# A change to a kernel

A Trainium2 kernel in Tile for eight cores. Each change is traced through the code before it is run; then its result is given, and at the end why.

## The inputs

From the reference program:

~~~python
D_MODEL = 1024
BATCH = 1
SEQ = 512
DEPTH = 2
GRID_W = 64
CTX_LEN = 256
E_CONV = 768
CONV_WIDTH = 31
E_FOURIER = 512
FOURIER_GROUPS = 4
E_REC = 768
REC_HEADS = 6
REC_KEY = E_REC // REC_HEADS
REC_VAL = E_REC // REC_HEADS
CHUNK = 32
N_BRANCH = 3
EPS = 1e-6
K_MAX = 1.0 - 1e-6
_SPLIT_SIZES = (E_CONV, E_CONV, E_CONV,
                E_FOURIER, E_FOURIER,
                E_REC, E_REC, E_REC, E_REC, E_REC,
                N_BRANCH * D_MODEL)
D_IN = 3 * E_CONV + 2 * E_FOURIER + 5 * E_REC + N_BRANCH * D_MODEL
kernel_name = "hybrid_conv_fourier_hgrn2_dit_block"
_drawn_inputs = setup_float32
def setup_float32(seed: int = 0) -> dict:
    key = jax.random.key(0)
    ks = jax.random.split(key, 24)
    def nrm(k, shape, scale):
        return jax.random.normal(k, shape, jnp.float32) * scale
    return {
        "x": nrm(ks[0], (BATCH, SEQ, D_MODEL), 1.0),
        "c": nrm(ks[1], (BATCH, D_MODEL), 1.0),
        "ctx": nrm(ks[2], (BATCH, CTX_LEN, D_MODEL), 1.0),
        "c_ctx": nrm(ks[3], (D_MODEL,), 1.0),
        "w_ada": nrm(ks[4], (DEPTH, D_MODEL, 3 * D_MODEL), 0.5 * D_MODEL ** -0.5),
        "b_ada": nrm(ks[5], (DEPTH, 3 * D_MODEL), 0.02),
        "norm_g": 1.0 + nrm(ks[6], (DEPTH, D_MODEL), 0.02),
        "w_in": nrm(ks[7], (DEPTH, D_MODEL, D_IN), D_MODEL ** -0.5),
        "conv_w": nrm(ks[8], (DEPTH, CONV_WIDTH, 1, E_CONV), CONV_WIDTH ** -0.5),
        "conv_b": nrm(ks[9], (DEPTH, E_CONV), 0.02),
        "conv_ln_g": 1.0 + nrm(ks[10], (DEPTH, E_CONV), 0.02),
        "conv_ln_b": nrm(ks[11], (DEPTH, E_CONV), 0.02),
        "rec_lb": nrm(ks[12], (2, DEPTH, E_REC), 0.5),
        "rec_norm_g": 1.0 + nrm(ks[13], (DEPTH, E_REC), 0.02),
        "w_pa": nrm(ks[14], (DEPTH, E_CONV, D_MODEL), E_CONV ** -0.5),
        "w_pb": nrm(ks[15], (DEPTH, E_FOURIER, D_MODEL), E_FOURIER ** -0.5),
        "w_pc": nrm(ks[16], (DEPTH, E_REC, D_MODEL), E_REC ** -0.5),
        "w_out": nrm(ks[17], (DEPTH, D_MODEL, D_MODEL), D_MODEL ** -0.5),
        "final_g": 1.0 + nrm(ks[18], (D_MODEL,), 0.02),
    }
def setup_float32(seed=0):
    import zlib
    import numpy as np
    out = dict(_drawn_inputs(seed))
    spreads = {}
    factors = {'ctx': 8.0,
     'c_ctx': 8.0,
     'b_ada': 3.797,
     'norm_g': 7.487,
     'conv_b': 8.0,
     'conv_ln_g': 21.452,
     'conv_ln_b': 23.277,
     'rec_lb': 2.737,
     'rec_norm_g': 8.0,
     'final_g': 8.497}
    for name, (base, spread) in spreads.items():
        noise = np.random.default_rng([zlib.crc32(name.encode()), seed]).standard_normal(out[name].shape)
        drawn = base * np.exp(spread * noise) if base else spread * noise
        out[name] = __import__('jax').numpy.asarray(drawn.astype(out[name].dtype))
    for name, factor in factors.items():
        out[name] = (out[name] * factor).astype(out[name].dtype)
    return out
def setup_inputs():
    return {k: jnp.asarray(v).astype(jnp.bfloat16) for k, v in setup_float32(0).items()}
~~~

## The kernel

This version passes the check below. Parts that the changes do not touch are left out, as marked.

~~~python
import math
import ml_dtypes
import numpy as np
import concourse.bass as bass
from concourse import mybir
FP = mybir.dt.float32
BF = mybir.dt.bfloat16
U16 = mybir.dt.uint16
AF = mybir.ActivationFunctionType
OP = mybir.AluOpType
GROUPS = [list(range(8))]
EPS = 1e-6
LN_FMIN = float(math.log(1.0 - float(np.float32(1.0 - 1e-6))))
NEG_LN_KMAX = float(-math.log(float(np.float32(1.0 - 1e-6))))
A_VAL, A_GATE, A_Z, B_U, B_Z, Q_, FF, FB, I_, C_Z, GATES = (
# ... lines 16 to 24 left out
def _tables():
# ... lines 26 to 42 left out
    t5 = np.stack([c5, -s5]).astype(bf)
# ... lines 44 to 57 left out
def kernel(tc, ins, outs):
    nc = tc.nc
    V, S, G, T = nc.vector, nc.scalar, nc.gpsimd, nc.tensor
    tab = {k: nc.inline_tensor(v, name="cst_" + k) for k, v in _tables().items()}
    pid = nc.partition_id()
    head = pid % 6
    grp = pid // 2
    par = pid % 2
    from contextlib import ExitStack
    with ExitStack() as es:
        cp = es.enter_context(tc.sbuf_pool(name="cp", bufs=1))
        wp = es.enter_context(tc.sbuf_pool(name="wp", bufs=1))
        s0p = tc.sbuf_pool(name="s0p", bufs=1)
        su = s0p.__enter__()
        ps = es.enter_context(tc.psum_pool(name="ps", bufs=1))
        def P_mm(dt=FP):
            return ps.tile([128, 1024 if dt == FP else 2048], dt, tag="mm", bufs=2, name="mm")
        def P_rc(dt=FP):
            return ps.tile([128, 1024 if dt == FP else 2048], dt, tag="rc", bufs=2, name="rc")
        def gather(dst, src, nm, pat, ns=5000):
            with tc.collective(replica_groups=GROUPS, shared_outs=[dst], sems=1, stream=nm) as cc:
                (recv,) = cc.sems
                inc = cc.remote_dma_broadcast_einops(dst, src, remote_sem=recv, repeat=pat)
                cc.wait_inc(recv, inc, acquire=[dst], expected_ns=ns)
# ... lines 82 to 89 left out
        wada = [su.tile([128, 8, 384], BF, name="wada0", tag="wada0"),
                wp.tile([128, 8, 384], BF, name="wada1", tag="w_pc")]
# ... lines 92 to 100 left out
        eps_t = cp.tile([128, 1], FP, name="eps_t")
# ... lines 102 to 109 left out
        V.scalar_tensor_tensor(cs2[:], cth[:], 1.0, cT[:], OP.add, OP.mult)
        csl = cp.tile([128, 8, 2], BF, name="csl")
        V.tensor_scalar(csl[:].rearrange("p k v -> p v k"), cs2[:].rearrange("p (v k) -> p v k", v=2), 0.5, None, OP.mult)
        prA_p = P_rc(BF)
        T.transpose(prA_p[:, 0:32], prmA[:], ident[0:32, 0:32])
        prA = cp.tile([128, 32], FP, name="prA")
        V.tensor_copy(prA[:], prA_p[:, 0:32])
        modT = [cp.tile([128, 8, 6], FP, name=f"modT{l}") for l in range(2)]
        def do_mod(l):
            mp = P_rc()
            for o in range(3):
                for k in range(8):
                    T.matmul(mp[:, 2 * o:2 * o + 2], lhsT=wada[l][:, k, 128 * o:128 * o + 128], rhs=csl[:, k, :],
                             start=(k == 0), stop=(k == 7), skip_group_check=True)
            ms_ = cp.tile([128, 6], FP, name=f"modsh{l}")
            V.tensor_tensor(ms_[:].rearrange("p (o v) -> p o v", v=2), mp[:, 0:6].rearrange("p (o v) -> p o v", v=2),
                            prA[:, 3 * l:3 * l + 3].unsqueeze(2).to_broadcast([128, 3, 2]), OP.add)
            gather(modT[l][:], ms_[:], f"mod{l}", "R p f -> S p R f")
        def mod_vecs(l):
            mv = modT[l][:].rearrange("p r (o v) -> p (r o) v", v=2)
            g = cp.tile([128, 8, 2], FP, name=f"g{l}")
            V.scalar_tensor_tensor(g[:], mv[:, 8:16, :], 1.0,
                                   prA[:, 6 + 8 * l:14 + 8 * l].unsqueeze(2).to_broadcast([128, 8, 2]), OP.add, OP.mult)
            return g, mv[:, 0:8, :], mv[:, 16:24, :]
        do_mod(0)
        xp_ = P_mm(BF)
        for k in range(8):
            T.transpose(xp_[:, 96 * k:96 * k + 96], xo[:, 128 * k:128 * k + 128], ident[0:96, 0:96])
        xpv = xp_[:, 0:768].rearrange("p (k t) -> p k t", t=96)
# ... lines 139 to 145 stand in the diff
                for j in range(n):
                    T.matmul(mp[:, 0:96], lhsT=ones_m[:], rhs=t[:, j, :], start=(i == 0 and j == 0),
                             stop=(i == len(sqs) - 1 and j == n - 1))
            return mp
        sq0 = su.tile([128, 8, 96], BF, tag="sq0", name="sq0")
        S.activation(sq0[:, 0:4], xT[:, 0:4], AF.Square)
        V.tensor_tensor(sq0[:, 4:8], xT[:, 4:8], xT[:, 4:8], OP.mult)
        ms0 = mean_square([(sq0, 8)])
        rs0 = su.tile([128, 96], FP, name="rs0")
        with tc.issue_after(last_tanh.ins if hasattr(last_tanh, "ins") else last_tanh):
# ... lines 156 to 186 stand in the diff
        prm = su.tile([128, 128], BF, name="prm")
        V.memset(prm[:], 0.0)
        nc.sync.dma_start(out=prm[0:62, 0:96], in_=ins["conv_w"][:, :, 0, :].rearrange("l w c -> (l w) c"))
        nc.sync.dma_start(out=prm[62:64, 0:96], in_=ins["conv_b"][:, :])
        nc.sync.dma_start(out=prm[64:80, 0:96], in_=ins["conv_ln_g"][:, :].rearrange("l (k p) -> (l k) p", p=96))
        nc.sync.dma_start(out=prm[80:96, 0:96], in_=ins["conv_ln_b"][:, :].rearrange("l (k p) -> (l k) p", p=96))
        nc.sync.dma_start(out=prm[96:100, :], in_=ins["rec_lb"].rearrange("d l c -> (d l) c")[:, bass.ds(head * 128, 128)])
        nc.sync.dma_start(out=prm[100:102, :], in_=ins["rec_norm_g"][:, bass.ds(head * 128, 128)])
        prmT_p = P_rc(BF)
# ... lines 196 to 201 stand in the diff
        identf = cp.tile([128, 128], FP, name="identf")
        with tc.issue_after(getattr(dq, "ins", dq)):
            load_win(0, win, slice(3, 6))
            nc.sync.dma_start(out=mask[:], in_=tab["mask"][:, :, :].rearrange("d s t -> s d t"))
            nc.sync.dma_start(out=te[:], in_=tab["te"][bass.ds(par, 1), :, :].rearrange("o e f -> (o e) f"))
            nc.sync.dma_start(out=wada[1][:], in_=ins["w_ada"][1].rearrange("(k p) n -> p k n", p=128))
            nc.sync.dma_start(out=identf[:], in_=tab["identf"][:, :])
        def load_mix(l, after=None):
            pa = wp.tile([96, 8, 1024], BF, tag="w_pa", name=f"w_pa{l}")
            pb = wp.tile([128, 8, 1024], BF, tag="w_pb", name=f"w_pb{l}")
            pc = wp.tile([128, 6, 1024], BF, tag="w_pc", name=f"w_pc{l}")
            if after is not None:
                for t in (pa, pb, pc):
                    V.tensor_copy(t[0:1, 0, 0:1], after)
            nc.sync.dma_start(out=pb[0:64], in_=ins["w_pb"][l].rearrange("(k p) n -> p k n", p=64))
            nc.sync.dma_start(out=pa[:], in_=ins["w_pa"][l].rearrange("(k p) n -> p k n", p=96))
            nc.sync.dma_start(out=pc[:], in_=ins["w_pc"][l].rearrange("(k p) n -> p k n", p=128))
            return pa, pb, pc
        ones_ln = cp.tile([96, 96], BF, name="ones_ln")
        V.memset(ones_ln[:], 1.0)
        ones_r = cp.tile([128, 128], BF, name="ones_r")
        V.memset(ones_r[:], 1.0 / 128.0)
        rmask = cp.tile([128, 768], BF, name="rmask")
        V.memset(rmask[:], 1.0)
        V.memset(rmask[:].rearrange("p (n c) -> p n c", c=128)[:, :, 0:1], 0.0)
        dlt = cp.tile([128, 2], FP, name="dlt")
# ... lines 228 to 230 left out
        ed = cp.tile([128, 2], FP, name="ed")
        S.activation(ed[:], dlt[:], AF.Exp)
        nl1 = cp.tile([128, 2], FP, name="nl1")
        S.activation(nl1[:], ed[:], AF.Ln, bias=1.0)
        lb1 = cp.tile([128, 2], FP, name="lb1")
        V.tensor_tensor(lb1[:], dlt[:], nl1[:], OP.subtract)
        S.activation(lb1[:], lb1[:], AF.Exp)
        ux = cp.tile([96, 542], BF, name="ux")
        uc = cp.tile([96, 286], BF, name="uc")
        G.memset(ux[:], 0.0)
        G.memset(uc[:], 0.0)
        KB = [cp.tile([128, 4, 24, 32], BF, name=f"KB{d}") for d in range(2)]
        KR = [cp.tile([128, 24, 32], BF, name=f"KR{d}") for d in range(2)]
        K64 = [cp.tile([128, 6, 128], BF, name=f"K64{d}") for d in range(2)]
        K32 = [cp.tile([128, 6, 256], BF, name=f"K32{d}") for d in range(2)]
        Asb = [cp.tile([128, 6, 128], BF, name=f"Asb{d}") for d in range(2)]
        for d in range(2):
            for i in range(4):
                G.memset(KB[d][:, i].bitcast(FP), 0.0)
            G.memset(KR[d][:].bitcast(FP), 0.0)
            G.memset(K64[d][:].bitcast(FP), 0.0)
            G.memset(K32[d][:].bitcast(FP), 0.0)
            G.memset(Asb[d][:].bitcast(FP), 0.0)
        def make_dg(l):
            d_ = cp.tile([96, 31, 96], BF, tag="dg", name=f"dg{l}")
            for j in range(31):
                G.tensor_scalar(d_[:, j, :], ident[0:96, 0:96], prmT[0:96, 31 * l + j:31 * l + j + 1], 0.5, OP.mult, OP.mult)
# ... lines 258 to 271 stand in the diff
                                 start=(k == 0), stop=(k == 7))
                else:
                    mm_ = T.matmul(psum[0:wd, 0:512], lhsT=w[:, k], rhs=h_[:, :, 0:64], start=(k == 0), stop=(k == 7))
            last_pe[0] = getattr(mm_, "ins", mm_)
        def own_view(psum, wd, l):
# ... lines 277 to 285 stand in the diff
                for k in range(2):
                    nc.sync.dma_start(out=t2[:, k], in_=tab["t2"][k].rearrange("(a p) t -> p a t", p=128))
            return t5, t2
        def layer(l, win, mixw, tabs, hook=None):
            t5, t2 = tabs
            nt = 96 if l == 0 else 64
            nch = 6 if l == 0 else 4
            NT = 768 if l == 0 else 512
            bufA = sp.tile([128, 8, 3, 96], BF, tag="bufA", name=f"bufA{l}")
            G.memset(bufA[64:96, :, 2, 0:nt], 0.0)
            bufG = sp.tile([128, 8, 3, 96], BF, tag="bufG", name=f"bufG{l}")
            rA = sp.tile([128, 8, 3, 96], BF, tag="rA", name=f"rA{l}")
            rG = sp.tile([128, 8, 3, 96], BF, tag="rG", name=f"rG{l}")
            rC = sp.tile([128, 8, 96], BF, tag="rC", name=f"rC{l}")
            def a2a(dst, src, nm):
                with tc.collective(replica_groups=GROUPS, shared_outs=[dst], sems=1, stream=nm) as cc:
                    (recv,) = cc.sems
                    pat = "R p S f -> S p R f" if len(src.shape) == 3 else "R p S a f -> S p R a f"
# ... lines 304 to 306 left out
            for d, nm in enumerate(("ff", "fb")):
                zp = P_mm()
                proj_nat(win[nm], 128, l, zp)
                z = sp.tile([128, 768], FP, tag=f"z{d}", name="z")
                e = sp.tile([128, 768], FP, tag=f"e{d}", name="e")
                if l == 0:
                    V.tensor_scalar(z[:], zp[:, 0:768], -30.0, None, OP.max)
                    S.activation(e[:], z[:], AF.Exp, scale=-1.0)
# ... lines 315 to 324 left out
            proj_nat(win["v"], 128, l, vp)
            vT = sp.tile([128, 768], BF, tag="vT", name="vT")
            S.copy(vT[:], vp[:, 0:768])
            vq = P_rc(BF)
            for n in range(6):
                T.transpose(vq[:, 128 * n:128 * n + 128], vT[:, 128 * n:128 * n + 128], ident[:])
            V.tensor_copy(v[:].rearrange("p n c -> p (n c)"), vq[:, 0:768])
            for d in range(2):
                fwd = d == 0
                Lg, u = E[d], zc[d]
                l1 = sp.tile([128, 24, 32], FP, tag="tmp", name="tmp", bufs=3)[:].rearrange("p a b -> p (a b)")
                S.activation(l1, E[d][:], AF.Ln, bias=1.0)
                G.tensor_tensor(u[:], zc[d][:], l1, OP.add)
                if l == 0:
                    V.tensor_scalar(Lg[:], l1, -1.0, LN_FMIN, OP.mult, OP.max)
                else:
                    S.activation(E[d][:], E[d][:], AF.Ln, scale=lb1[:, d:d + 1], bias=1.0)
                    V.tensor_tensor(Lg[:], E[d][:], l1, OP.subtract)
                    V.tensor_scalar(Lg[:], Lg[:], LN_FMIN, None, OP.max)
                b = sp.tile([128, 768], FP, tag=f"b{d}", name="b")
                V.tensor_tensor_scan(b[:], rmask[:], Lg[:], 0.0, OP.mult, OP.add)
                B = sp.tile([128, 6], FP, tag=f"B{d}", name="B")
                V.tensor_copy(B[:], b[:].rearrange("p (n c) -> p n c", c=128)[:, :, 127])
                if not fwd:
                    V.tensor_tensor(b[:], Lg[:], b[:], OP.subtract)
                a = b
                c = u
                V.scalar_tensor_tensor(c[:], u[:], NEG_LN_KMAX, a[:], OP.max, OP.add)
# ... lines 353 to 369 stand in the diff
                fwd = d == 0
                a, c, B, dec = ab[d], cc_[d], Bd[d], decd[d]
                a6 = a[:].rearrange("p (n c) -> p n c", c=128)
                c6 = c[:].rearrange("p (n c) -> p n c", c=128)
                q6 = q[:].rearrange("p (n c) -> p n c", c=128)
                ke = sp.tile([128, 6, 128], BF, tag="eq", name="ke", bufs=2)
                if fwd:
                    tmp = sp.tile([128, 24, 32], FP, tag="tmp", name="tmp", bufs=3)
                    tv = tmp[:].rearrange("p a b -> p (a b)").rearrange("p (n c) -> p n c", c=128)
                    V.tensor_tensor(tv, B[:].unsqueeze(2).to_broadcast([128, 6, 128]), c6, OP.subtract)
                    S.activation(ke[:], tv, AF.Exp)
                else:
                    S.activation(ke[:], c6, AF.Exp, scale=-1.0)
                kp = P_rc(BF)
                for n in range(6):
                    T.transpose(kp[:, 128 * n:128 * n + 128], ke[:, n, :], ident[:])
                keT = sp.tile([128, 6, 128], BF, tag="keT", name="keT")
                S.copy(keT[:].rearrange("p n c -> p (n c)"), kp[:, 0:768])
                sd = P_rc()
                for n in range(6):
                    T.matmul(sd[:, 128 * n:128 * n + 128], lhsT=keT[:, n, :], rhs=v[:, n, :], start=True, stop=True,
                             skip_group_check=True)
# ... lines 392 to 411 left out
                else:
                    tmp = sp.tile([128, 24, 32], FP, tag="tmp", name="tmp", bufs=3)
# ... lines 414 to 420 left out
                tmp = sp.tile([128, 24, 32], FP, tag="tmp", name="tmp", bufs=3)
# ... lines 422 to 437 left out
                tmp = sp.tile([128, 24, 32], FP, tag="tmp", name="tmp", bufs=3)
# ... lines 439 to 453 left out
                tmp = sp.tile([128, 24, 32], FP, tag="tmp", name="tmp", bufs=3)
# ... lines 455 to 462 left out
                for i in range(4):
                    sl = slice(0, 8 * i + 8) if fwd else slice(8 * i, 32)
                    w_ = sl.stop - sl.start
                    ix = 8 * i + rb
                    tmp = sp.tile([128, 24, 32], FP, tag="tmp", name="tmp", bufs=3)
# ... lines 468 to 499 left out
                for n in range(nch):
                    T.matmul(brv[:, 16 * n:16 * n + 16, lt], lhsT=KR[d][:, 4 * n:4 * n + 4, :],
                             rhs=qb[:].rearrange("p (m c) -> p m c", c=8)[:, 16 * n:16 * n + 16, lt],
                             start=True, stop=True, skip_group_check=True)
# ... lines 504 to 508 left out
            bup = P_mm()
            proj_nat(win["bu"], 128, l, bup, ctx=(l == 0))
            with tc.high_priority():
                bu = sp.tile([128, 768], BF, tag="vT", name="bu")
                S.copy(bu[:, 0:NT], bup[:, 0:NT])
            ucp = P_mm()
            for n in range(nch):
                T.matmul(ucp[:, 128 * n:128 * n + 128], lhsT=bu[:, 128 * n:128 * n + 128], rhs=te[:], start=True, stop=True,
                         skip_group_check=True)
            with tc.high_priority():
                ucs = sp.tile([128, 6, 128], BF, tag="m", bufs=2, name="ucs")
                S.copy(ucs[:, 0:nch, :].rearrange("p n c -> p (n c)"), ucp[:, 0:NT])
            cvp = P_mm()
            for j in range(31):
                T.matmul(cvp[0:96, 0:512], lhsT=dgl[:, j, :], rhs=ux[:, j:j + 512], start=(j == 0), stop=(j == 30))
                if l == 0:
                    T.matmul(cvp[0:96, 512:768], lhsT=dgl[:, j, :], rhs=uc[:, j:j + 256], start=(j == 0), stop=(j == 30))
            with tc.high_priority():
                cb = prmT[0:96, 62 + l:63 + l]
# ... lines 528 to 543 stand in the diff
                    T.matmul(fp_[0:64, 0:512], lhsT=ucs[:, n, 64 * cs:64 * cs + 64], rhs=t5[:, cs, n, :],
                             start=(cs == 0 and n == 0), stop=(cs == 1 and n == 3))
            if l == 0:
                for cs in range(2):
                    for n in range(2):
                        T.matmul(fp_[0:64, 512:768], lhsT=ucs[:, 4 + n, 64 * cs:64 * cs + 64], rhs=t2[:, cs, n, :],
                                 start=(cs == 0 and n == 0), stop=(cs == 1 and n == 1))
            with tc.high_priority():
# ... lines 552 to 558 stand in the diff
            proj_nat(win["cz"], 128, l, czp, ctx=(l == 0))
            with tc.high_priority():
                cth_ = sp.tile([128, 768], FP, tag="f", bufs=3, name="cth_")
                S.activation(cth_[:, 0:NT], czp[:, 0:NT], AF.Tanh, scale=0.5)
                V.scalar_tensor_tensor(czs[:, 0:NT], cth_[:, 0:NT], 1.0, czp[:, 0:NT], OP.add, OP.mult)
            op_ = P_rc()
            for n in range(nch):
                o = op_[:, 128 * n:128 * n + 128]
                todo = []
                for d in range(2):
                    todo.append((v[:, n, :], Asb[d][:, n, :]))
                    stb, qi, before = un[d]
                    if before[n] is not None:
                        todo.append((stb[:, before[n], :], qi[:, n, :]))
                for i, (a_, b_) in enumerate(todo):
                    T.matmul(o, lhsT=a_, rhs=b_, start=(i == 0), stop=(i == len(todo) - 1), skip_group_check=True)
            osq = sp.tile([128, 768], BF, tag="eq", bufs=2, name="osq")
            sqa = S.activation(osq[:, 0:NT], op_[:, 0:NT], AF.Square)
            with tc.issue_after(getattr(sqa, "ins", sqa)):
                S.preload_act_table_set("natural_log_exp_and_others")
            oz = sp.tile([128, 768], FP, tag="z0", name="oz")
            V.tensor_tensor(oz[:, 0:NT], op_[:, 0:NT], czs[:, 0:NT], OP.mult)
            mp = P_rc()
            T.matmul(mp[:, 0:512], lhsT=ones_r[:], rhs=osq[:, 0:512], start=True, stop=True)
            if l == 0:
                T.matmul(mp[:, 512:768], lhsT=ones_r[:], rhs=osq[:, 512:768], start=True, stop=True)
            rs = sp.tile([128, 768], FP, tag="e0", name="rs")
            S.activation(rs[:, 0:NT], mp[:, 0:NT], AF.Ln, bias=eps_t[:])
            S.activation(rs[:, 0:NT], rs[:, 0:NT], AF.Exp, scale=-0.5)
            rg = prmT[:, 100 + l:101 + l]
            bufC = sp.tile([128, 8, 96], BF, tag="qi1", name=f"bufC{l}")
            V.scalar_tensor_tensor(bufC[:, :, 0:64], oz[:, 0:512].rearrange("p (r t) -> p r t", t=64), rg,
                                   rs[:, 0:512].rearrange("p (r t) -> p r t", t=64), OP.mult, OP.mult)
            if l == 0:
                V.scalar_tensor_tensor(bufC[:, :, 64:96], oz[:, 512:768].rearrange("p (r t) -> p r t", t=32), rg,
                                       rs[:, 512:768].rearrange("p (r t) -> p r t", t=32), OP.mult, OP.mult)
            a2a(rC[:, :, 0:nt], bufC[:, :, 0:nt], "C")
            def gate_tile(j):
                p = P_mm()
                proj_own(win[f"g{j}"], 128, l, p)
                with tc.high_priority():
                    S.activation(bufG[:, :, j, 0:nt].rearrange("p (h r) t -> p h r t", h=2), own_view(p, 128, l), AF.Tanh, scale=0.5)
            gate_tile(0)
            pa, pb, pc = mixw
# ... lines 603 to 609 stand in the diff
            V.tensor_tensor(xc[:, :, 0:nt], rA[0:96, :, 0, 0:nt], mus[:, 0:nt].unsqueeze(1).to_broadcast([96, 8, nt]), OP.subtract)
            sq = sp.tile([96, 8, 96], BF, tag="sqya", bufs=1, name="sq")
# ... lines 612 to 620 stand in the diff
            V.tensor_tensor(xc[:, :, 0:nt], xc[:, :, 0:nt], rst[:, 0:nt].unsqueeze(1).to_broadcast([96, 8, nt]), OP.mult)
            for r in range(8):
                V.tensor_scalar(xc[:, r, 0:nt], xc[:, r, 0:nt], prmT[0:96, 64 + 8 * l + r:65 + 8 * l + r],
                                prmT[0:96, 80 + 8 * l + r:81 + 8 * l + r], OP.mult, OP.add)
            tl = sp.tile([128, 768], FP, tag="f", bufs=3, name="tl")[0:96].rearrange("p (r t) -> p r t", t=96)
            ln_tanh = S.activation(tl[:, :, 0:nt], xc[:, :, 0:nt], AF.Tanh, scale=0.5)
# ... lines 627 to 634 stand in the diff
            if l == 1:
                xr_p = P_rc()
                for k in range(8):
                    T.transpose(xr_p[0:64, 128 * k:128 * k + 128], xT[:, k, 0:64], identf[:])
                xrow = [sp.tile([64, 512], FP, tag=("t2", "xrow")[i], name="xrow") for i in range(2)]
                for i in range(2):
                    S.copy(xrow[i][:], xr_p[0:64, 512 * i:512 * i + 512])
                gcol = sp.tile([128, 8, 64], BF, tag="qb", name="gcol")
                V.tensor_scalar(gcol[:], gate1[:, :, 0:1].to_broadcast([128, 8, 64]), 0.25, None, OP.mult)
                gr_p = P_rc()
                for k in range(8):
                    T.matmul(gr_p[0:64, 128 * k:128 * k + 128], lhsT=gcol[:, k, :], rhs=ident[:], start=True, stop=True, skip_group_check=True)
                gt1 = sp.tile([64, 1024], BF, tag="gt1", name="gt1")
                S.copy(gt1[:], gr_p[0:64, :])
            def gview(br):
                return rG[:, :, :, 0:nt].rearrange("p r j t -> p (r j) t")[:, 8 * br:8 * br + 8, :]
            def branch(kt, lhs, rhs, br):
                m = sp.tile([128, 8, 96], BF, tag="m", bufs=2, name="m")
                yp = P_mm()
                for hh in range(2):
                    yv = yp[:, 512 * hh:512 * hh + 4 * nt].rearrange("p (j t) -> p j t", t=nt)
                    for j in range(4):
                        for r in range(kt):
                            T.matmul(yv[:, j, :], lhsT=lhs(r, 4 * hh + j), rhs=rhs(r), start=(r == 0), stop=(r == kt - 1), skip_group_check=True)
                    V.scalar_tensor_tensor(m[:, 4 * hh:4 * hh + 4, 0:nt], gview(br)[:, 4 * hh:4 * hh + 4, :], 1.0, yv, OP.add, OP.mult)
# ... lines 660 to 667 stand in the diff
            yT = sp.tile([128, 8, 96], BF, tag="keT", name="yT")
            for hh in range(2):
                hs = slice(4 * hh, 4 * hh + 4)
# ... lines 671 to 731 stand in the diff
        def k32v(K, n, h):
            return K[:, n, 0:128] if h == 0 else K[:, n, 128:256]
        with tc.issue_after(getattr(last_aff, "ins", last_aff)):
            do_mod(1)
# ... lines 736 to 752 stand in the diff
~~~

## The check

Each version is built for the chip and then run in the instruction-level simulator with its race detector on. The run must end, and the outputs must be finite and agree with the reference within bounds. A version can fail by a data race, a semaphore race, a deadlock, NaN or inf, wrong values, a read of memory that it has not written, or a refusal by the build. The simulator fills memory that was never written with NaN and refuses most reads of bytes that still belong to an earlier tile. Tile gives a tile its slot at its first write; tiles of one tag take their slots in the order in which the code first writes them, while other ready work may be reordered; a deadlock over slots is found when the kernel is built.

## Change 1, to the kernel above

~~~diff
--- before.py
+++ after.py
@@ -139,7 +139,7 @@
         xT = cp.tile([128, 8, 96], FP, name="xT")
         S.copy(xT[:, :, 64:96], xpv[:, :, 64:96])
         V.tensor_tensor(xT[:, :, 0:64], xpv[:, :, 0:64], embo[:], OP.add)
-        hT = [cp.tile([128, 8, 4, 96], BF, name=f"hT{i}") for i in range(2)]
+        hT = [cp.tile([128, 8, 2, 96], BF, name=f"hT{i}") for i in range(4)]
         def mean_square(sqs):
             mp = P_rc()
             for i, (t, n) in enumerate(sqs):
@@ -156,31 +156,35 @@
             S.preload_act_table_set("natural_log_exp_and_others")
         S.activation(rs0[:], ms0[:, 0:96], AF.Ln, bias=eps_t[:])
         S.activation(rs0[:], rs0[:], AF.Exp, scale=-0.5)
-        xn0 = [su.tile([128, 4, 96], BF, name=f"xn0{i}") for i in range(2)]
-        for i in range(2):
-            V.tensor_tensor(xn0[i][:], xT[:, 4 * i:4 * i + 4, :], rs0[:].unsqueeze(1).to_broadcast([128, 4, 96]), OP.mult)
+        xn0 = [su.tile([128, 2, 96], BF, name=f"xn0{i}") for i in range(4)]
+        for i in range(4):
+            V.tensor_tensor(xn0[i][:], xT[:, 2 * i:2 * i + 2, :], rs0[:].unsqueeze(1).to_broadcast([128, 2, 96]), OP.mult)
             gather(hT[i][:], xn0[i][:], f"H{i}", "R p k t -> S p R k t")
         g0, s0, gate0 = mod_vecs(0)
         for k in range(8):
-            h_ = hT[k // 4][:, :, k % 4, :]
+            h_ = hT[k // 2][:, :, k % 2, :]
             V.tensor_scalar(h_[:, :, 0:64], h_[:, :, 0:64], g0[:, k, 0:1], s0[:, k, 0:1], OP.mult, OP.add)
             last_aff = V.tensor_scalar(h_[:, :, 64:96], h_[:, :, 64:96], g0[:, k, 1:2], s0[:, k, 1:2], OP.mult, OP.add)
         w_in = ins["w_in"]
-        MT = [("ff", FF + head * 128, 128), ("fb", FB + head * 128, 128), ("q", Q_ + head * 128, 128),
-              ("v", I_ + head * 128, 128), ("ag", A_GATE + pid * 96, 96), ("av", A_VAL + pid * 96, 96),
-              ("bu", B_U + grp * 128, 128), ("bz", B_Z + pid * 64, 64),
-              ("az", A_Z + pid * 96, 96), ("cz", C_Z + head * 128, 128),
-              ("g0", GATES + pid * 384, 128), ("g1", GATES + pid * 384 + 128, 128),
-              ("g2", GATES + pid * 384 + 256, 128)]
+        MT = [("ff", [(FF + head * 128, 128)]), ("fb", [(FB + head * 128, 128)]), ("q", [(Q_ + head * 128, 128)]),
+              ("v", [(I_ + head * 128, 128)]), ("agb", [(A_GATE + pid * 96, 96), (B_Z + pid * 64, 32)]),
+              ("av", [(A_VAL + pid * 96, 96)]), ("bu", [(B_U + grp * 128, 128)]),
+              ("azb", [(A_Z + pid * 96, 96), (B_Z + pid * 64 + 32, 32)]), ("cz", [(C_Z + head * 128, 128)]),
+              ("g0", [(GATES + pid * 384, 128)]), ("g1", [(GATES + pid * 384 + 128, 128)]),
+              ("g2", [(GATES + pid * 384 + 256, 128)])]
         def load_win(l, res, sel_, after=None):
             d_ = None
-            for nm, off, wd in MT[sel_]:
+            for nm, parts in MT[sel_]:
                 t = wp.tile([128, 8, 128], BF, tag="wi", bufs=6, name=f"wi_{nm}{l}")
                 if after is not None:
                     V.tensor_copy(t[0:1, 0, 0:1], after)
                     after = None
-                d_ = nc.sync.dma_start(out=t[:, :, 0:wd], in_=w_in[l][:, bass.ds(off, wd)].rearrange("(k p) n -> p k n", p=128))
-                res[nm] = t[:, :, 0:wd]
+                o = 0
+                for off, wd in parts:
+                    d_ = nc.sync.dma_start(out=t[:, :, o:o + wd],
+                                           in_=w_in[l][:, bass.ds(off, wd)].rearrange("(k p) n -> p k n", p=128))
+                    o += wd
+                res[nm] = t[:, :, 0:o]
             return d_
         win = {}
         load_win(0, win, slice(0, 2))
@@ -196,6 +200,7 @@
         T.transpose(prmT_p[:, 0:128], prm[:], ident[:])
         prmT = cp.tile([128, 128], FP, name="prmT")
         V.tensor_copy(prmT[:], prmT_p[:, 0:128])
+        es.enter_context(tc.manual_schedule(engines={mybir.EngineType.SP}))
         dq = load_win(0, win, slice(2, 3), hT[0][0:1, 0, 0, 0:1])
         te = cp.tile([128, 128], BF, name="te")
         mask = cp.tile([128, 4, 128], U16, name="mask")
@@ -258,14 +263,14 @@
             return d_
         def proj_nat(w, wd, l, psum, ctx=True):
             for k in range(8):
-                h_ = hT[k // 4][:, :, k % 4, :]
+                h_ = hT[k // 2][:, :, k % 2, :]
                 T.matmul(psum[0:wd, 0:512], lhsT=w[:, k, :], rhs=h_[:, :, 0:64], start=(k == 0), stop=(k == 7))
                 if ctx:
                     T.matmul(psum[0:wd, 512:768], lhsT=w[:, k, :], rhs=h_[:, :, 64:96], start=(k == 0), stop=(k == 7))
         last_pe = [None]
         def proj_own(w, wd, l, psum):
             for k in range(8):
-                h_ = hT[k // 4][:, :, k % 4, :]
+                h_ = hT[k // 2][:, :, k % 2, :]
                 if l == 0:
                     for hh in range(2):
                         mm_ = T.matmul(psum[0:wd, 512 * hh:512 * hh + 384], lhsT=w[:, k], rhs=h_[:, 4 * hh:4 * hh + 4, :],
@@ -277,9 +282,11 @@
             if l == 0:
                 return psum[0:wd, :].rearrange("p (h c) -> p h c", h=2)[:, :, 0:384].rearrange("p h (r t) -> p h r t", t=96)
             return psum[0:wd, 0:512].rearrange("p (h r t) -> p h r t", h=2, t=64)
-        def load_tab(l):
+        def load_tab(l, after=None):
             t5 = sp.tile([128, 2, 4, 512], BF, tag="t5", name=f"t5{l}")
             t2 = sp.tile([128, 2, 2, 256], BF, tag="t2", name="t2") if l == 0 else None
+            if after is not None:
+                V.tensor_copy(t5[0:1, 0, 0, 0:1], after)
             for k in range(2):
                 nc.sync.dma_start(out=t5[:, k], in_=tab["t5"][k].rearrange("(a p) t -> p a t", p=128))
             if l == 0:
@@ -353,17 +360,27 @@
                 dec = sp.tile([128, 6], FP, tag=f"dec{d}", name="dec")
                 S.activation(dec[:], B[:], AF.Exp)
                 ab[d], cc_[d], Bd[d], decd[d] = a, c, B, dec
+            def v4(t, n0=0, n1=128):
+                return t[n0:n1].rearrange("p (h r t) -> p h r t", h=2, t=96)[:, :, :, 0:nt]
+            def h4(ap):
+                return ap.rearrange("p (h r) t -> p h r t", h=2)
             agp = P_mm()
-            proj_nat(win["ag"], 96, l, agp, ctx=(l == 0))
+            proj_own(win["agb"], 128, l, agp)
+            sb = sp.tile([64, 8, 96], BF, tag="sb", name="sb")
             with tc.high_priority():
                 tg = sp.tile([128, 768], FP, tag="f", bufs=3, name="tg")
-                S.activation(tg[0:96, 0:NT], agp[0:96, 0:NT], AF.Tanh, scale=0.5)
+                ov = own_view(agp, 128, l)
+                S.activation(v4(tg), ov, AF.Tanh, scale=0.5)
+                V.scalar_tensor_tensor(h4(sb[0:32, :, 0:nt]), v4(tg)[96:128], 1.0, ov[96:128], OP.add, OP.mult)
             avp = P_mm()
-            proj_nat(win["av"], 96, l, avp, ctx=(l == 0))
+            proj_own(win["av"], 96, l, avp)
             with tc.high_priority():
-                V.scalar_tensor_tensor(ux[:, 15:527], tg[0:96, 0:512], 1.0, avp[0:96, 0:512], OP.add, OP.mult)
+                ov = own_view(avp, 96, l)
+                V.scalar_tensor_tensor(ux[:, 15:527].rearrange("p (h r t) -> p h r t", h=2, t=64), v4(tg)[0:96, :, :, 0:64], 1.0,
+                                       ov[:, :, :, 0:64], OP.add, OP.mult)
                 if l == 0:
-                    V.scalar_tensor_tensor(uc[:, 15:271], tg[0:96, 512:768], 1.0, avp[0:96, 512:768], OP.add, OP.mult)
+                    V.scalar_tensor_tensor(uc[:, 15:271].rearrange("p (h r t) -> p h r t", h=2, t=32), v4(tg)[0:96, :, :, 64:96], 1.0,
+                                           ov[:, :, :, 64:96], OP.add, OP.mult)
             dgl = make_dg(l)
             un = {}
             for d in range(2):
@@ -528,16 +545,14 @@
                 S.activation(bufA[0:96, :, 0, 0:64], cvp[0:96, 0:512].rearrange("p (r t) -> p r t", t=64), AF.Identity, bias=cb)
                 if l == 0:
                     S.activation(bufA[0:96, :, 0, 64:96], cvp[0:96, 512:768].rearrange("p (r t) -> p r t", t=32), AF.Identity, bias=cb)
-            def own_silu2(nm, wd, out4, post=None):
-                p = P_mm()
-                proj_own(win[nm], wd, l, p)
-                ov = own_view(p, wd, l)
-                with tc.high_priority():
-                    th = sp.tile([128, 768], FP, tag="f", bufs=3, name="th")[:].rearrange("p (h r t) -> p h r t", h=2, t=96)
-                    S.activation(th[0:wd, :, :, 0:nt], ov, AF.Tanh, scale=0.5)
-                    V.scalar_tensor_tensor(out4, th[0:wd, :, :, 0:nt], 1.0, ov, OP.add, OP.mult)
-            sb = sp.tile([96, 8, 96], BF, tag="sqya", name="sb")[0:64]
-            own_silu2("bz", 64, sb[:, :, 0:nt].rearrange("p (h r) t -> p h r t", h=2))
+            azp = P_mm()
+            proj_own(win["azb"], 128, l, azp)
+            with tc.high_priority():
+                th = sp.tile([128, 768], FP, tag="f", bufs=3, name="th")
+                ov = own_view(azp, 128, l)
+                S.activation(v4(th), ov, AF.Tanh, scale=0.5)
+                V.scalar_tensor_tensor(h4(sb[32:64, :, 0:nt]), v4(th)[96:128], 1.0, ov[96:128], OP.add, OP.mult)
+                V.scalar_tensor_tensor(h4(bufA[0:96, :, 1, 0:nt]), v4(th)[0:96], 1.0, ov[0:96], OP.add, OP.mult)
             fp_ = P_mm()
             for cs in range(2):
                 for n in range(4):
@@ -552,7 +567,6 @@
                 V.tensor_tensor(bufA[0:64, :, 2, 0:64], fp_[0:64, 0:512].rearrange("p (r t) -> p r t", t=64), sb[:, :, 0:64], OP.mult)
                 if l == 0:
                     V.tensor_tensor(bufA[0:64, :, 2, 64:96], fp_[0:64, 512:768].rearrange("p (r t) -> p r t", t=32), sb[:, :, 64:96], OP.mult)
-            own_silu2("az", 96, bufA[0:96, :, 1, 0:nt].rearrange("p (h r) t -> p h r t", h=2))
             a2a(rA[0:96, :, :, 0:nt], bufA[0:96, :, :, 0:nt], "A")
             czs = sp.tile([128, 768], BF, tag="czs", name="czs")
             czp = P_mm()
@@ -603,7 +617,7 @@
             mu = P_rc()
             with tc.issue_after(last_pe[0]):
                 for r in range(8):
-                    T.matmul(mu[0:96, 0:nt], lhsT=ones_ln[:], rhs=rA[0:96, r, 0, 0:nt], start=(r == 0), stop=(r == 7))
+                    mm_ = T.matmul(mu[0:96, 0:nt], lhsT=ones_ln[:], rhs=rA[0:96, r, 0, 0:nt], start=(r == 0), stop=(r == 7))
             mus = sp.tile([96, 96], FP, tag="mus", name="mus")
             V.tensor_scalar(mus[:, 0:nt], mu[0:96, 0:nt], 1.0 / 768.0, None, OP.mult)
             xc = sp.tile([128, 768], FP, tag="f", bufs=3, name="xc")[0:96].rearrange("p (r t) -> p r t", t=96)
@@ -612,9 +626,12 @@
             sqa = S.activation(sq[:, :, 0:nt], xc[:, :, 0:nt], AF.Square)
             with tc.issue_after(getattr(sqa, "ins", sqa)):
                 S.preload_act_table_set("natural_log_exp_and_others")
+            with tc.issue_after(getattr(mm_, "ins", mm_)):
+                gate_tile(1)
             var = P_rc()
-            for r in range(8):
-                T.matmul(var[0:96, 0:nt], lhsT=ones_ln[:], rhs=sq[:, r, 0:nt], start=(r == 0), stop=(r == 7))
+            with tc.issue_after(last_pe[0]):
+                for r in range(8):
+                    mv_ = T.matmul(var[0:96, 0:nt], lhsT=ones_ln[:], rhs=sq[:, r, 0:nt], start=(r == 0), stop=(r == 7))
             rst = sp.tile([96, 96], FP, tag="rst", name="rst")
             S.activation(rst[:, 0:nt], var[0:96, 0:nt], AF.Ln, scale=1.0 / 768.0, bias=eps_t[0:96])
             S.activation(rst[:, 0:nt], rst[:, 0:nt], AF.Exp, scale=-0.5)
@@ -627,8 +644,8 @@
             V.tensor_tensor(xc[:, :, 0:nt], xc[:, :, 0:nt], rA[0:96, :, 1, 0:nt], OP.mult)
             ya = sp.tile([96, 8, 96], BF, tag="sqya", bufs=1, name="ya")
             V.scalar_tensor_tensor(ya[:, :, 0:nt], tl[:, :, 0:nt], 1.0, xc[:, :, 0:nt], OP.add, OP.mult)
-            gate_tile(1)
-            gate_tile(2)
+            with tc.issue_after(getattr(mv_, "ins", mv_)):
+                gate_tile(2)
             if hook is not None:
                 hook()
             a2a(rG[:, :, :, 0:nt], bufG[:, :, :, 0:nt], "Gt")
@@ -660,8 +677,13 @@
                 return m
             js = lambda w: (lambda r, j: w[:, r, 128 * j:128 * j + 128])
             mb_ = branch(8, js(pb[0:64]), lambda r: rA[0:64, r, 2, 0:nt], 1)
-            po = wp.tile([128, 8, 1024], BF, tag="w_pb", name=f"w_po{l}")
-            nc.sync.dma_start(out=po[:], in_=ins["w_out"][l].rearrange("(k p) n -> p k n", p=128))
+            poA = sp.tile([128, 4, 1024], BF, tag="t5", name=f"w_poA{l}")
+            poB = wp.tile([128, 4, 1024], BF, tag="w_pb", name=f"w_poB{l}")
+            wo = ins["w_out"][l].rearrange("(k p) n -> p k n", p=128)
+            nc.sync.dma_start(out=poA[:], in_=wo[:, 0:4, :])
+            nc.sync.dma_start(out=poB[:], in_=wo[:, 4:8, :])
+            def po(k):
+                return (poA if k < 4 else poB)[:, k % 4, :]
             mc_ = branch(6, js(pc), lambda r: rC[:, r, 0:nt], 2)
             V.tensor_tensor(mb_[:, :, 0:nt], mc_[:, :, 0:nt], mb_[:, :, 0:nt], OP.add)
             ma_ = branch(8, js(pa), lambda r: ya[:, r, 0:nt], 0)
@@ -671,61 +693,60 @@
                 V.scalar_tensor_tensor(yT[:, hs, 0:nt], ma_[:, hs, 0:nt], 0.5, mb_[:, hs, 0:nt], OP.mult, OP.add)
             with tc.issue_after(getattr(ln_tanh, "ins", ln_tanh)):
                 S.preload_act_table_set("natural_log_exp_and_others")
-            ow = [P_mm() for _ in range(2)]
+            ow = [P_mm(), P_mm(), P_rc()]
             if l == 0:
-                for j in range(8):
-                    o = ow[j // 4][:, 96 * (j % 4):96 * (j % 4) + 96]
-                    for k in range(8):
-                        T.matmul(o, lhsT=po[:, k, 128 * j:128 * j + 128], rhs=yT[:, k, :], start=(k == 0), stop=(k == 7),
-                                 skip_group_check=True)
                 t1 = sp.tile([128, 768], FP, tag="e1", name="t1")[:].rearrange("p (j t) -> p j t", t=96)
                 xg = sp.tile([128, 768], FP, tag="z0", name="xg")[:].rearrange("p (j t) -> p j t", t=96)
                 sqx = sp.tile([128, 768], BF, tag="q", name="sqx")[:].rearrange("p (j t) -> p j t", t=96)
-                for hh in range(2):
-                    hs = slice(4 * hh, 4 * hh + 4)
-                    owv = ow[hh][:, 0:384].rearrange("p (j t) -> p j t", t=96)
-                    for vv, sl in ((0, slice(0, 64)), (1, slice(64, 96))):
-                        n_ = sl.stop - sl.start
-                        V.scalar_tensor_tensor(t1[:, hs, sl], owv[:, :, sl], 0.25, gate0[:, hs, vv:vv + 1].to_broadcast([128, 4, n_]), OP.mult, OP.mult)
+                streams = ((0, slice(0, 64), 64), (1, slice(64, 96), 32))
+                for pi, (j0, j1) in enumerate(((0, 4), (4, 6), (6, 8))):
+                    nj = j1 - j0
+                    hs = slice(j0, j1)
+                    owv = ow[pi][:, 0:96 * nj].rearrange("p (j t) -> p j t", t=96)
+                    for j in range(j0, j1):
+                        for k in range(8):
+                            T.matmul(owv[:, j - j0, :], lhsT=po(k)[:, 128 * j:128 * j + 128], rhs=yT[:, k, :], start=(k == 0), stop=(k == 7),
+                                     skip_group_check=True)
+                    for vv, sl, n_ in streams:
+                        V.scalar_tensor_tensor(t1[:, hs, sl], owv[:, :, sl], 0.25, gate0[:, hs, vv:vv + 1].to_broadcast([128, nj, n_]), OP.mult, OP.mult)
                     V.tensor_tensor(xT[:, hs, :], xT[:, hs, :], t1[:, hs, :], OP.add)
                     S.activation(sqx[:, hs, :], xT[:, hs, :], AF.Square)
-                    for vv, sl in ((0, slice(0, 64)), (1, slice(64, 96))):
-                        n_ = sl.stop - sl.start
-                        V.tensor_tensor(xg[:, hs, sl], xT[:, hs, sl], g1[:, hs, vv:vv + 1].to_broadcast([128, 4, n_]), OP.mult)
+                    for vv, sl, n_ in streams:
+                        G.tensor_tensor(xg[:, hs, sl], xT[:, hs, sl], g1[:, hs, vv:vv + 1].to_broadcast([128, nj, n_]), OP.mult)
                 msx = mean_square([(sqx, 8)])
                 rsx = sp.tile([128, 96], FP, tag="mus", name="rsx")
                 S.activation(rsx[:], msx[:, 0:96], AF.Ln, bias=eps_t[:])
                 S.activation(rsx[:], rsx[:], AF.Exp, scale=-0.5)
                 hwn = sp.tile([128, 8, 96], BF, tag="qi0", name="hown")
-                for hh in range(2):
-                    hs = slice(4 * hh, 4 * hh + 4)
-                    hown = hwn[:, hs, :]
-                    V.tensor_tensor(xg[:, hs, :], xg[:, hs, :], rsx[:].unsqueeze(1).to_broadcast([128, 4, 96]), OP.mult)
-                    for vv, sl in ((0, slice(0, 64)), (1, slice(64, 96))):
-                        n_ = sl.stop - sl.start
-                        V.tensor_tensor(hown[:, :, sl], xg[:, hs, sl], s1[:, hs, vv:vv + 1].to_broadcast([128, 4, n_]), OP.add)
-                    gather(hT[hh][:], hown, f"H{hh}", "R p k t -> S p R k t")
+                for pi in range(4):
+                    hs = slice(2 * pi, 2 * pi + 2)
+                    V.tensor_tensor(xg[:, hs, :], xg[:, hs, :], rsx[:].unsqueeze(1).to_broadcast([128, 2, 96]), OP.mult)
+                    for vv, sl, n_ in streams:
+                        V.tensor_tensor(hwn[:, hs, sl], xg[:, hs, sl], s1[:, hs, vv:vv + 1].to_broadcast([128, 2, n_]), OP.add)
+                    gather(hT[pi][:], hwn[:, hs, :], f"H{pi}", "R p k t -> S p R k t")
             else:
-                fgt = sp.tile([128, 2, 1024], FP, tag="t5", name="fgt")[0:64]
                 fg = wp.tile([64, 1024], BF, tag="wi", bufs=6, name="fg")
                 nc.sync.dma_start(out=fg[:], in_=ins["final_g"][:].partition_broadcast(64))
-                tmpx, xfg = fgt[:, 0, :], fgt[:, 1, :]
-                ssx = sp.tile([64, 4], FP, tag="ssx", name="ssx")
-                for hh in range(2):
-                    cs_ = slice(512 * hh, 512 * hh + 512)
+                ssx = sp.tile([64, 5], FP, tag="ssx", name="ssx")
+                xfg = [sp.tile([128, 768], FP, tag="f", bufs=3, name="xfg")[0:64, 0:512] for _ in range(2)]
+                for pi, (c0, c1) in enumerate(((0, 512), (512, 768), (768, 1024))):
+                    n_, hh = c1 - c0, c0 // 512
+                    xr_ = xrow[hh][:, c0 % 512:c0 % 512 + n_]
                     for j in range(8):
-                        T.matmul(ow[hh][0:64, 0:512], lhsT=yT[:, j, 0:64], rhs=po[:, j, cs_], start=(j == 0), stop=(j == 7))
-                    V.tensor_tensor(tmpx[:, cs_], ow[hh][0:64, 0:512], gt1[:, cs_], OP.mult)
-                    V.tensor_tensor(xrow[hh][:], xrow[hh][:], tmpx[:, cs_], OP.add)
-                    S.activation(tmpx[:, cs_], xrow[hh][:], AF.Square, accum_out=ssx[:, hh:hh + 1])
-                    V.tensor_tensor(xfg[:, cs_], xrow[hh][:], fg[:, cs_], OP.mult)
-                V.tensor_tensor(ssx[:, 2:3], ssx[:, 0:1], ssx[:, 1:2], OP.add)
-                S.activation(ssx[:, 3:4], ssx[:, 2:3], AF.Ln, scale=1.0 / 1024.0, bias=eps_t[0:64])
-                S.activation(ssx[:, 3:4], ssx[:, 3:4], AF.Exp, scale=-0.5)
+                        T.matmul(ow[pi][0:64, 0:n_], lhsT=yT[:, j, 0:64], rhs=po(j)[:, c0:c1], start=(j == 0), stop=(j == 7))
+                    tx = sp.tile([128, 24, 32], FP, tag="tmp", bufs=3, name="tx")[:].rearrange("p a b -> p (a b)")[0:64, 0:n_]
+                    V.tensor_tensor(tx, ow[pi][0:64, 0:n_], gt1[:, c0:c1], OP.mult)
+                    V.tensor_tensor(xr_, xr_, tx, OP.add)
+                    S.activation(tx, xr_, AF.Square, accum_out=ssx[:, pi:pi + 1])
+                    V.tensor_tensor(xfg[hh][:, c0 % 512:c0 % 512 + n_], xr_, fg[:, c0:c1], OP.mult)
+                V.tensor_tensor(ssx[:, 3:4], ssx[:, 0:1], ssx[:, 1:2], OP.add)
+                V.tensor_tensor(ssx[:, 3:4], ssx[:, 3:4], ssx[:, 2:3], OP.add)
+                S.activation(ssx[:, 4:5], ssx[:, 3:4], AF.Ln, scale=1.0 / 1024.0, bias=eps_t[0:64])
+                S.activation(ssx[:, 4:5], ssx[:, 4:5], AF.Exp, scale=-0.5)
                 for hh in range(2):
                     cs_ = slice(512 * hh, 512 * hh + 512)
                     xf = sp.tile([64, 512], BF, tag="eq", bufs=2, name="xf")
-                    V.tensor_scalar(xf[:], xfg[:, cs_], ssx[:, 3:4], None, OP.mult)
+                    V.tensor_scalar(xf[:], xfg[hh], ssx[:, 4:5], None, OP.mult)
                     allx = wp.tile([64, 8, 512], BF, tag=("w_pa", "w_pc")[hh], name="allx")
                     gather(allx[:], xf[:], f"O{hh}", "R p f -> S p R f")
                     nc.sync.dma_start(out=outs[0][0].rearrange("(r p) d -> p r d", p=64)[:, :, cs_], in_=allx[:])
@@ -736,17 +757,16 @@
             g1, s1, gate1 = mod_vecs(1)
         s0p.__exit__(None, None, None)
         sp = es.enter_context(tc.sbuf_pool(name="sp", bufs=1, reuse_waits="tile"))
-        es.enter_context(tc.manual_schedule(engines={mybir.EngineType.SP}))
         tab0 = load_tab(0)
-        load_win(0, win, slice(6, 13))
+        load_win(0, win, slice(6, 12))
         mix0 = load_mix(0)
         nxt = {}
         def hook0():
             nxt["win"] = {}
             load_win(1, nxt["win"], slice(0, 6))
-            nxt["tab"] = load_tab(1)
         layer(0, win, mix0, tab0, hook0)
-        load_win(1, nxt["win"], slice(6, 10))
-        mix1 = load_mix(1, hT[1][0:1, 0, 0, 0:1])
-        load_win(1, nxt["win"], slice(10, 13))
-        layer(1, nxt["win"], mix1, nxt["tab"])
+        tab1 = load_tab(1, hT[3][0:1, 0, 0, 0:1])
+        load_win(1, nxt["win"], slice(6, 9))
+        mix1 = load_mix(1, hT[3][0:1, 0, 0, 0:1])
+        load_win(1, nxt["win"], slice(9, 12))
+        layer(1, nxt["win"], mix1, tab1)
~~~

### Trace

1. Diff, hunk by hunk.
   - hT becomes four [128, 8, 2, 96] tiles, xn0 becomes four [128, 2, 96] tiles, and streams H2 and H3 are added.
   - MT has 12 entries. `agb` and `azb` hold two column ranges in one `wi` tile (6 slots).
   - `manual_schedule` on SP is entered before `dq`, not after the `sp` pool opens.
   - `load_tab` gains `after`.
   - ag, av, az and bz go through `proj_own`; `sb` gets its own tag, [64, 8, 96] BF.
   - `gate_tile(1)` moves between the mu and var matmuls and `gate_tile(2)` follows var's last matmul, each under `issue_after`.
   - w_out is split into poA (tag t5) and poB (tag w_pb).
   - The output projection runs in three pieces over `ow = [P_mm(), P_mm(), P_rc()]`, xg is computed on G, and four final gathers follow.
   - fgt is replaced by tags f and tmp; ssx has 5 columns.
   - The layer 1 loads are reordered.

2. hT indices. k=0 gives hT[0][:, :, 0, :]; k=5 gives hT[2][:, :, 1, :]; k=7 gives hT[3][:, :, 1, :]. Each is [128, 8, 96], as the projections and the affine loop expect. The gather for i=3 reads xT[:, 6:8], so all eight k are written. The final gather with pi=0..3 writes the same k pairs.

3. May a peer's late H write land while this core still reads hT? The sender's hwn needs msx, which needs yT, which needs branches reading rG, rA and rC. This core sends Gt only after the Tanh of `gate_tile(2)` has read its PSUM result. The other projections feed A, C or Gt before it. Every local read of hT therefore precedes the peer's send. Closed by `a2a(rG[...], bufG[...], "Gt")`, which still follows `gate_tile(2)` in the dataflow.

4. Packed weights. `agb`: o=0 takes 96 columns of A_GATE, o=96 takes 32 of B_Z+pid*64, total 128. `azb`: 96 of A_Z, then 32 at B_Z+pid*64+32. `res[nm] = t[:, :, 0:o]` is 128 wide and fully written. `av` is 96 wide, and `proj_own(win["av"], 96, ...)` matches.

5. Column order in ux. Previously column r*64+t came from `h_[:, :, 0:64]`. For layer 0, `proj_own` puts r=5, t=3 in bank 1 at column 96+3; own_view gives h=1, r'=1, t=3. The ux view places that at 15+4*64+64+3 = 15+5*64+3, which matches. The context half takes t 64:96 into uc as h, r, t=32, also matching. For layer 1 own_view uses t=64 over columns 0:512, and v4(tg) uses a row of 96 with 0:64 written and read. No unwritten column of tg is read.

6. Operands. `v4(tg)[96:128]` is SBUF and `ov[96:128]` is PSUM, both starting at partition 96; the output is sb[0:32] or sb[32:64], one quadrant of 32 each. Only one tensor input is in PSUM, and the PSUM page in the Trainium skill permits at most one for VectorE. Only one is in SBUF, so the two-SBUF-input quadrant hang does not arise. The layer 0 ov slice with t 0:64 has free steps 512, 96, 1, which do not merge (4*96=384). That is three free dimensions. The ISA layout quoted in the skill has 3-D and 4-D patterns; it does not give this instruction's form, so a small doubt remains.

7. sb contents. Partitions 0:32 are the first 32 bz columns, 32:64 the next. Both halves are written before `sb[:, :, 0:64]` multiplies fp_. The factor is (tanh+1)*x, as before. bufA slot 1 still gets 96 partitions before a2a "A"; the memset of bufA[64:96, :, 2] remains.

8. The wi ring and SP order, layer 0. Tiles 0..5 are ff, fb, q, v, agb, av. Then bu takes ff's slot, azb fb's, cz q's, g0 v's, g1 agb's, g2 av's. SP issues tab0, these six, then mix0. Does any slot owner need mix0? No: ff through av are projections from hT. wada1 shares w_pc with pc0, and its readers, the matmuls of `do_mod(1)`, read only wada1 and csl.

9. Next, hook0 loads ff1..av1 into the slots of bu..g2. The last waits for `gate_tile(2)`, which needs var, sq and rA, none behind it on SP. poA then waits for t50's last Fourier matmul, and poB for pb0's branch. No cycle.

10. Layer 1 order on SP: t51, bu1, azb1, cz1, pb/pa/pc, g0, g1, g2. t51 waits for poA0's matmuls and for hT[3] through `V.tensor_copy(t5[0:1, 0, 0, 0:1], after)`. bu1, azb1 and cz1 wait for ff1, fb1 and q1, which need only hT. pb1 waits for poB0. g0..g2 wait for v1, agb1 and av1. Then poA1 waits for t51's readers, and fg takes bu1's slot. Every wait points to work whose own loads stand earlier on SP.

11. The earlier `manual_schedule` start. From dq on, SP runs q (after hT[0]), v, agb, av, mask, te, wada1, identf. hT[0] needs x, the mod0 gather and prA, loaded earlier. The mod1 gather follows wada1. Could prm's loads be stuck behind dq? Even then the initial hT values do not read prm. The context manager now exits after sp on the ExitStack; the printed lines show no instruction depending on that.

12. PE edges. mu follows gate 0's last matmul, gate 1 follows mu's last, var follows gate 1's last, gate 2 follows var's last. gate 1 needs wi_g1 and an mm slot from two tiles back, freed by czp's readers. sq needs xc only. The chain is acyclic. `mm_` in `proj_own` is local there, so the layer's own name is mu's matmul.

13. PSUM. mm and rc hold two tiles of two banks each, 8 banks in all. First writes in rc run var, xr_p and gr_p in layer 1, then ow[2], then msx in layer 0. In layer 0, pi=1 uses columns 0:192 of ow[1] for j=4,5; pi=2 uses ow[2] for j=6,7. Each group ends before the next starts in that bank, so clearing bits spoils no open sum. Vector reads wait on the same-bank tracking.

14. xg on G: xT, g1 and xg are all SBUF FP, legal for GpSimd. hs 0:4, 4:6, 6:8 fills all eight. V then multiplies by rsx per pair. g1 comes from the enclosing `mod_vecs(1)`, written before layer 0 is called.

15. Layer 1 end. c0 = 0, 512, 768 gives xrow slices 0:512, 0:256, 256:512; matmul widths 512, 256, 256 fit a bank. xfg[0] and xfg[1] are filled fully. ssx 0+1+2 goes to column 3, the inverse root to column 4. xc and tl, earlier f tiles, were last read for ya, so the f slots free.

16. Space. t5 stays 8192 bytes, poB is under pb's 16384, hT and xn0 totals are unchanged; sb adds 1536 bytes. The total cannot be formed from the printed lines; growth is small.

17. Weighing. No step ended in a fault. The riskiest new access is poA in t5 with t51 following it; it is closed by the tag's first-write order t50, poA0, t51, poA1 and by loads in the same order on SP. Lesser doubts are the three-dimensional VectorE operand and the earlier SP scheduling scope. The forecast is that the version passes.

Verdict before the run: it passes the check (chance of passing: 80 in 100).

### Result

The version was refused by the build.

~~~text
AssertionError: scalar_tensor_tensor: in1 lowers to [[1024, 96], [512, 2], [96, 4], [1, 64]], which has 3 free dimensions of more than one element; the compiler back end takes at most two besides the partition dimension (contiguous dimensions merge: slice or rearrange the operand so that they do, or issue one scalar_tensor_tensor per outer index) (the compiler back end: "ScalarTensorTensor instruction requires 2D or 3D inputs")
~~~

## Trying a fix

Step 6 names the operand but leaves it as a doubt: in layer 0, `ov[:, :, :, 0:64]` is the message's in1, steps 512, 96, 1 and counts 2, 4, 64. Its twin `ov[:, :, :, 64:96]` for `uc` has the same shape. Each needs one instruction per h.

~~~diff
--- before.py
+++ after.py
@@ -377,9 +377,10 @@
             with tc.high_priority():
                 ov = own_view(avp, 96, l)
-                V.scalar_tensor_tensor(ux[:, 15:527].rearrange("p (h r t) -> p h r t", h=2, t=64), v4(tg)[0:96, :, :, 0:64], 1.0,
-                                       ov[:, :, :, 0:64], OP.add, OP.mult)
-                if l == 0:
-                    V.scalar_tensor_tensor(uc[:, 15:271].rearrange("p (h r t) -> p h r t", h=2, t=32), v4(tg)[0:96, :, :, 64:96], 1.0,
-                                           ov[:, :, :, 64:96], OP.add, OP.mult)
+                for hh in range(2):
+                    V.scalar_tensor_tensor(ux[:, 15 + 256 * hh:271 + 256 * hh].rearrange("p (r t) -> p r t", t=64),
+                                           v4(tg)[0:96, hh, :, 0:64], 1.0, ov[:, hh, :, 0:64], OP.add, OP.mult)
+                    if l == 0:
+                        V.scalar_tensor_tensor(uc[:, 15 + 128 * hh:143 + 128 * hh].rearrange("p (r t) -> p r t", t=32),
+                                               v4(tg)[0:96, hh, :, 64:96], 1.0, ov[:, hh, :, 64:96], OP.add, OP.mult)
             dgl = make_dg(l)
             un = {}
~~~

Each half now has two free dimensions, r and t, and the halves cover `ux` 15:271 and 271:527 and `uc` 15:143 and 143:271. The `sb` and `bufA` operands merge to two already, since their t range fills the 384 columns of a half. No tile is added. The remaining risk is a fault that the build refusal hid: the earlier SP scheduling scope, the new PE edges, or the space total with left-out lines. Chance of passing: 77 in 100.

The patched version was refused by the build.

~~~text
ValueError: Not enough space for pool "sp" with 97.90625 kb per partition, max_allocated=0 in MemoryType.SB. There was 96.84375 kb per partition left
Pool allocated at kernel.py:760
~~~

### A second try, on top of the first

The first fault is gone; the build now reaches the space total that it hid. Pool `sp` needs 97.90625 kb per partition and 96.84375 kb are left, so 1.0625 kb, or 1088 bytes, are missing. The change gave `sb` its own tag `sb`: 8*96 BF elements, 1536 bytes. Before, it shared `sqya` with `sq` and `ya`. `ssx` grows by only 4 bytes, and `poA` fits in `t5`. A repair must free 1088 bytes. Putting `sb` back on `sqya` frees 1536, and its longer life allows it: `sb` is last read by the `fp_` products, before A is sent, while `sq` follows from `rA`. In layer 1, `sb` waits for the branch over layer 0's `ya`, which ends before the new `hT` is gathered.

~~~diff
--- before.py
+++ after.py
@@ -367,5 +367,5 @@
             agp = P_mm()
             proj_own(win["agb"], 128, l, agp)
-            sb = sp.tile([64, 8, 96], BF, tag="sb", name="sb")
+            sb = sp.tile([64, 8, 96], BF, tag="sqya", bufs=1, name="sb")
             with tc.high_priority():
                 tg = sp.tile([128, 768], FP, tag="f", bufs=3, name="tg")
~~~

Without the tag `sb`, pool `sp` needs 97.90625 - 1.5 = 96.40625 kb, below 96.84375. First writes in `sqya` run `sb`, `sq`, `ya` in each layer, and each waits only on work that already precedes it, so no cycle arises in the printed lines. A left-out tile on `sqya` is unlikely. The build stopped before scheduling, so a deadlock from the new PE edges or SP order, or a race, may still appear. Chance of passing: 77 in 100.

The patched version passed the check.

The run confirms that each refusal is gone and that no race, deadlock or wrong value lay behind them; the patched version was not run on a chip. The patch cures both faults and keeps every part of the change except the separate tag of `sb`. It gives up a slot for `sb` that is independent of `sq` and `ya`. The second try guessed, with "unlikely", that no left-out tile uses `sqya`; the pass fits that. The first try's reason for the `sb` and `bufA` operands, that t fills the 384 columns of a half, holds in layer 0 for `ov` and `v4`. The `bufA` views, and `sb` and `v4` in layer 1, come to two because the step of h is four steps of r, so h and r merge.

## Why change 1 failed

The rule that decides the refusal comes from the message: `scalar_tensor_tensor` takes at most two free dimensions after merging. Before the change the flat slices `avp[0:96, 0:512]` and `avp[0:96, 512:768]` had one each, and own views reached the instruction only with all `0:nt` tokens, where rank and token merge.

The second refusal has another rule. Its message compares one total per partition for the pool with the space left. Slots belong to tags, so every new tag whose tiles are not placed with `offset=` adds its full size to that total, even if its tile is live only for a while. Tiles of one tag share one slot set, sized to the largest. In the kernel before the change `sb` had the size and tag of `sq` and `ya` and cost nothing of its own.

On a chip. The build refuses this version, so no program exists and nothing reaches a chip.

The trace in hindsight. Step 6 went wrong. It counted the pattern correctly, "That is three free dimensions", then left it as "a small doubt", and step 17 carried it as a lesser one while saying "No step ended in a fault". The assumption was that three free dimensions might fit. The passing kernel gave a warning: the partial-token slice of an own view had no precedent there. Step 6 named only the `0:64` slice; the `64:96` slice for `uc` has the same steps, with 32 columns in place of 64. Step 5 checked column order on both, which is right but leaves legality open.

Step 16 is the second miss. It saw that "sb adds 1536 bytes" and that the total could not be formed, then passed on with "growth is small". With the total unknown, the size of the growth decided nothing. What could be read from the lines was that `sb` ends before `sq` begins, so its new tag was not needed. Without it, the total comes to 96.40625 kb, only 0.4375 kb under the limit.

To carry over. When a change moves a `scalar_tensor_tensor` operand to a padded or split layout, reduce each operand to its merged free dimensions for each layer: a slice of part of the innermost run can stop a merge that the whole run allowed, and more than two free dimensions are refused. When it adds a tag and the space left is not known, treat the added bytes as an open fault, and look for a tag whose tiles are live at other times.
